# A change to a kernel

A Trainium2 kernel in raw Bass. Each change is traced through the code before it is run; then its result is given, and at the end why.

## The inputs

From the reference program:

~~~python
D_MODEL = 1024
BATCH = 1
SEQ = 1024
DEPTH = 1
MIX_WIDTH = D_MODEL
ATTN_WIDTH = MIX_WIDTH // 2
POOL_WIDTH = MIX_WIDTH - ATTN_WIDTH
N_DIFF_HEADS = 4
DIFF_HEAD_DIM = ATTN_WIDTH // N_DIFF_HEADS // 2
DIFF_V_DIM = 2 * DIFF_HEAD_DIM
POOL_WINDOWS = (2, 4, 8, 16)
N_POOL_GROUPS = len(POOL_WINDOWS)
POOL_GROUP_DIM = POOL_WIDTH // N_POOL_GROUPS
IN_WIDTH = 3 * ATTN_WIDTH + POOL_WIDTH
FF_MULTIPLE = 256
D_FF = ((8 * D_MODEL + 3 * FF_MULTIPLE - 1) // (3 * FF_MULTIPLE)) * FF_MULTIPLE
Q_BLOCK = 128
NORM_EPS = 1e-5
kernel_name = "hymba_diffattn_multiscale_pool_block"
_drawn_inputs = setup_inputs
def setup_inputs(seed: int = 0) -> dict:
    key = jax.random.key(seed)
    ks = jax.random.split(key, 14)
    f32 = jnp.float32
    def nrm(k, shape, fan_in):
        return jax.random.normal(k, shape, f32) * (fan_in ** -0.5)
    def gain(k, shape):
        return 1.0 + 0.02 * jax.random.normal(k, shape, f32)
    return {
        "x": jax.random.normal(ks[0], (BATCH, SEQ, D_MODEL), f32),
        "norm1_g": gain(ks[1], (DEPTH, D_MODEL)),
        "w_in": nrm(ks[2], (DEPTH, D_MODEL, IN_WIDTH), D_MODEL),
        "lam_qk": 0.1 * jax.random.normal(ks[3], (DEPTH, 4, DIFF_HEAD_DIM), f32),
        "subln_g": gain(ks[4], (DEPTH, DIFF_V_DIM)),
        "pool_w": nrm(ks[5], (DEPTH, N_POOL_GROUPS, POOL_GROUP_DIM, POOL_GROUP_DIM), POOL_GROUP_DIM),
        "pool_scale": gain(ks[6], (DEPTH, POOL_WIDTH)),
        "w_out": nrm(ks[7], (DEPTH, MIX_WIDTH, D_MODEL), MIX_WIDTH),
        "norm2_g": gain(ks[8], (DEPTH, D_MODEL)),
        "w_gate": nrm(ks[9], (DEPTH, D_MODEL, D_FF), D_MODEL),
        "w_up": nrm(ks[10], (DEPTH, D_MODEL, D_FF), D_MODEL),
        "w_down": nrm(ks[11], (DEPTH, D_FF, D_MODEL), D_FF),
        "final_g": gain(ks[12], (D_MODEL,)),
    }
def setup_inputs(seed=0):
    import zlib
    import numpy as np
    out = dict(_drawn_inputs(seed))
    spreads = {}
    factors = {'lam_qk': 8.0, 'subln_g': 5.884, 'pool_scale': 5.288, 'norm2_g': 5.004, 'final_g': 2.894}
    for name, (base, spread) in spreads.items():
        noise = np.random.default_rng([zlib.crc32(name.encode()), seed]).standard_normal(out[name].shape)
        drawn = base * np.exp(spread * noise) if base else spread * noise
        out[name] = __import__('jax').numpy.asarray(drawn.astype(out[name].dtype))
    for name, factor in factors.items():
        out[name] = (out[name] * factor).astype(out[name].dtype)
    return out
~~~

## The kernel

This version passes the check below. Parts that the changes do not touch are left out, as marked.

~~~python
import math
from contextlib import ExitStack
import concourse.bass as bass
from concourse import mybir
F32 = mybir.dt.float32
F32R = mybir.dt.float32r
ALU = mybir.AluOpType
ACT = mybir.ActivationFunctionType
ENG = mybir.EngineType
P = 128
BANK = 512
POOL_WINDOWS = (2, 4, 8, 16)
# ... lines 13 to 17 left out
KIB = 1024
def hybrid_block(nc, x, norm1_g, w_in, lam_qk, subln_g, pool_w, pool_scale, w_out,
                 norm2_g, w_gate, w_up, w_down, final_g, out):
    _, SEQ, D = x.shape
    HD = lam_qk.shape[2]
    VD = subln_g.shape[1]
    POOL = pool_scale.shape[1]
    G = POOL // P
    ATTN = D - POOL
    H = ATTN // VD
    FF = w_gate.shape[2]
    NT = SEQ // P
    KD = D // P
    NF = FF // P
    STEPS = NF // 2
    HALF = SEQ // 2
# ... lines 34 to 36 left out
    with ExitStack() as ctx:
# ... lines 38 to 41 left out
        R2 = R1 + 32 * KIB
        R3 = R2 + 64 * KIB
        RC = R3 + 48 * KIB
        def at(name, offset, shape, dt=F32):
            return nc.alloc_sbuf_tensor_at(name, [P, *shape], dt, offset=offset)
# ... lines 47 to 52 left out
        dn_hi = at("dn_hi", R0 + 32 * KIB, [2, D], F32R)
        dn_lo = at("dn_lo", R0 + 40 * KIB, [2, D], F32R)
        dn_raw = at("dn_raw", R0 + 48 * KIB, [2, D])
# ... lines 56 to 60 left out
        q_hi = at("q_hi", R2, [SEQ], F32R)
        q_lo = at("q_lo", R2 + 4 * KIB, [SEQ], F32R)
        k_hi = at("k_hi", R2 + 8 * KIB, [SEQ], F32R)
# ... lines 64 to 66 left out
        vT = at("vT", R2 + 24 * KIB, [SEQ])
        prob = at("prob", R2 + 28 * KIB, [2, 2, SEQ])
        attT_hi = at("attT_hi", R2 + 44 * KIB, [NT, 2 * P], F32R)
        attT_lo = at("attT_lo", R2 + 52 * KIB, [NT, 2 * P], F32R)
        o_sq = at("o_sq", R2 + 60 * KIB, [2 * P])
        o_rstd = at("o_rstd", R2 + 61 * KIB, [2 * P])
        junk = at("junk", R2 + 24 * KIB, [D])
        xn = at("xn", R2 + 28 * KIB, [2, D])
        PAD = max(POOL_WINDOWS)
        win = [at(f"win{i}", R2 + (28 + 5 * i) * KIB, [PAD + SEQ]) for i in range(2)]
        resid = [at("resid0", R2 + 38 * KIB, [SEQ]), at("resid1", R2 + 12 * KIB, [SEQ])]
        pw_raw = at("pw_raw", R2 + 16 * KIB, [G, P])
        pw_hi = at("pw_hi", R2 + 18 * KIB, [G, P], F32R)
        pw_lo = at("pw_lo", R2 + 20 * KIB, [G, P], F32R)
        res_hi = at("res_hi", R2 + 44 * KIB, [2, SEQ], F32R)
        res_lo = at("res_lo", R2 + 52 * KIB, [2, SEQ], F32R)
        x2 = at("x2", R2, [NT, D])
        h2T_lo = at("h2T_lo", R2 + 32 * KIB, [KD, SEQ], F32R)
        w_raw = at("w_raw", R3, [4, D])
        w_hi = at("w_hi", R3 + 16 * KIB, [4, D], F32R)
        w_lo = at("w_lo", R3 + 32 * KIB, [4, D], F32R)
# ... lines 88 to 91 left out
        gf_row = at("gf_row", RC + 8 * KIB, [D])
# ... lines 93 to 111 left out
        rs3 = at("rs3", small + 2080, [NT])
# ... lines 113 to 117 left out
        PS = ctx.enter_context(nc.psum_tensor("PS", [P, 8, BANK], F32))
        def bank(b):
            return PS[:, b, :]
# ... lines 121 to 127 left out
        dn_here = sem("dn_here")
# ... lines 129 to 139 left out
        res_ready, res_hi_ready, res_lo_ready = sem("res_ready"), sem("res_hi_ready"), sem("res_lo_ready")
        y_mm, y_out = sem("y_mm"), sem("y_out")
        qk_mm, qk_hi, qk_lo = sem("qk_mm"), sem("qk_hi"), sem("qk_lo")
        v_mm, v_raw = sem("v_mm"), sem("v_raw")
        s_mm, s_read, nb_ready, exp_done, att_ready = (
            sem("s_mm"), sem("s_read"), sem("nb_ready"), sem("exp_done"), sem("att_ready"))
        t_mm, t_hi, t_lo = sem("t_mm"), sem("t_hi"), sem("t_lo")
# ... lines 147 to 152 left out
        fw_hi, fw_lo, fd_hi, fd_lo = sem("fw_hi"), sem("fw_lo"), sem("fd_hi"), sem("fd_lo")
        gu_mm, silu_done, gated_ready, act_hi_ready, act_ready = (
            sem("gu_mm"), sem("silu_done"), sem("gated_ready"), sem("act_hi_ready"), sem("act_ready"))
        d_mm = sem("d_mm")
        d_free = sem("d_free")
        sq3, pow3, y_ready, out_done = sem("sq3"), sem("pow3"), sem("y_ready"), sem("out_done")
        def blk_u(g):
            return g + 1
        BLK_PW = G + 1
        def blk_qkv(h, c):
            return G + 1 + 3 * h + c + 1
        BLKS = G + 1 + 3 * H
# ... lines 165 to 183 stand in the diff
        WO_ORDER = list(range(H, KD)) + list(range(H))
        def wo_slot(n):
            return (n + 3) % 4
        block = ctx.enter_context(nc.Block())
        @block.sync
        def _(sp):
# ... lines 190 to 195 left out
            slot = [w_raw[:, c, :].rearrange("p (k n) -> p k n", k=KD) for c in range(4)]
# ... lines 197 to 224 left out
            for n, e in enumerate(WO_ORDER):
                if n == 0:
                    sp.wait_ge(wlo, blk_u(3))
                elif n < 4:
                    sp.wait_ge(wlo, blk_qkv(H - 1, wo_slot(n)))
                else:
                    sp.wait_ge(wo_lo, n - 3)
                sp.dma_start(w_raw[:, wo_slot(n), :], w_out_v[:, e, :]).then_inc(raw_here[wo_slot(n)], 16)
            sp.wait_ge(s_mm, H * NT)
# ... lines 234 to 240 stand in the diff
                cols = bass.ds(s * 2 * P + c * P, P) if not isinstance(s, int) else slice(s * 2 * P + c * P, s * 2 * P + c * P + P)
                sp.dma_start(slot[2 * c + kind], src[:, :, cols]).then_inc(raw_here[2 * c + kind], 16)
            for c in range(4):
                n = max(m for m in range(KD) if wo_slot(m) == c)
                sp.wait_ge(wo_lo, n + 1)
                load_gu(0, c // 2, c % 2)
            sp.wait_ge(o_mm, 4 * NPAIR)
            sp.dma_start(dn_raw[:, :, :], down_v[:, 0:2, :]).then_inc(dn_here, 16)
            sp.wait_ge(xn2_ready, NT)
            sp.dma_start(gf_row[:, :], final_g.rearrange("(a d) -> a d", a=1).to_broadcast([P, D])).then_inc(gf_here, 16)
            with nc.Fori(1, STEPS, engines=[ENG.SP]) as s:
                for c in range(4):
                    sp.wait_ge(fw_lo, s * 4 + (c - 3))
# ... lines 254 to 263 stand in the diff
            def link(ins):
                chain[0] += 1
                ins.then_inc(poolc, 1)
                gp.wait_ge(poolc, chain[0])
# ... lines 268 to 271 left out
            gp.wait_ge(mhalf_set, 1)
# ... lines 273 to 318 left out
            def low_dn(s):
                gp.wait_ge(fd_hi, s + 1)
                nc.gpsimd.tensor_tensor(dn_lo[:, :, :], dn_raw[:, :, :], dn_hi[:, :, :].bitcast(F32),
                                        ALU.subtract).then_inc(fd_lo, 1)
# ... lines 323 to 328 left out
            low_gu(0, 2)
            low_gu(0, 3)
            with nc.Fori(1, STEPS, engines=[ENG.Pool]) as s:
# ... lines 332 to 338 stand in the diff
                link(nc.gpsimd.tensor_scalar(ms[:, t:t + 1], ms[:, t:t + 1], 1.0 / D, NORM_EPS, ALU.mult, ALU.add))
                nc.gpsimd.tensor_tensor(rs3[:, t:t + 1], ms[:, t:t + 1], mhalf[:, 0:1], ALU.pow).then_inc(pow3, 1)
        @block.scalar
        def _(act):
            nc.scalar.preload_act_table_set("natural_log_exp_and_others")
            def split_hi(c, count):
                act.wait_ge(raw_here[c], 16 * count)
                nc.scalar.copy(w_hi[:, c, :], w_raw[:, c, :]).then_inc(whi, 1)
# ... lines 347 to 378 left out
            def u_copy(n):
                half, g = divmod(n, G)
                act.wait_ge(u_mm, n + 1)
                nc.scalar.copy(mixT[:, H + g, half * HALF:(half + 1) * HALF], bank(n % 4)).then_inc(u_raw, 1)
            def res_high(g):
                act.wait_ge(res_ready, g + 1)
                if g >= 2:
                    act.wait_ge(y_mm, 2 * (g - 1))
                nc.scalar.copy(res_hi[:, g % 2, :], resid[g % 2][:, :]).then_inc(res_hi_ready, 1)
            def y_copy(g):
                for half in range(2):
# ... lines 390 to 395 stand in the diff
            u_copy(G)
            split_hi(0, 2)
            u_copy(G + 1)
            split_hi(1, 2)
            res_high(0)
            u_copy(G + 2)
            split_hi(2, 2)
            res_high(1)
# ... lines 404 to 420 stand in the diff
                act.wait_ge(t_mm, i + 1)
                if kind == "V":
                    if h:
                        act.wait_ge(pv_mm, NPAIR * h)
                    dst = v_hi[:, k0:k0 + nb, :]
                else:
                    done = NPAIR * h + n // 2
                    if done:
                        act.wait_ge(pv_mm, done)
                    dst = attT_hi[:, k0:k0 + nb, (n % 2) * P:(n % 2 + 1) * P]
                nc.scalar.copy(dst, blocks(4 + i % 2, nb)).then_inc(t_hi, 1)
# ... lines 432 to 454 left out
            def wout_high(n):
                e, c = WO_ORDER[n], wo_slot(n)
                count = (1 if c == 3 else 1 + H) + 1 + (n >= 4)
                if n == 0:
                    act.wait_ge(v_mm, 2 * H)
                act.wait_ge(raw_here[c], 16 * count)
                nc.scalar.copy(wout_hi[:, e, :], w_raw[:, c, :]).then_inc(wo_hi, 1)
            def mix_high(t):
                if t == 0:
                    act.wait_ge(qk_mm, 4 * H)
                if t == 2:
                    act.wait_ge(v_mm, 2 * H)
                act.wait_ge(mix_ready, NPAIR * (H - 1) + t // 2 + 1)
                if t >= 4:
                    act.wait_ge(o_mm, 4 * (t // 2 - 1))
# ... lines 470 to 515 stand in the diff
                            split_hi(0, 3 + h)
                        if s == 3:
                            act.wait_ge(qk_mm, 4 * h + 4)
                            split_hi(1, 3 + h)
                        if s == 4:
                            act.wait_ge(v_mm, 2 * h + 2)
# ... lines 522 to 538 stand in the diff
            wout_high(6)
            o_rsqrt(h, 3)
            wout_high(7)
            mix_high(2)
            mix_high(3)
            def square_x2(t):
# ... lines 545 to 547 left out
                nc.scalar.activation(xn2[:, t % 2, :], x2[:, t, :], ACT.Square, accum_out=ss2[:, t:t + 1]).then_inc(sq2, 1)
            def hi_x2(t):
                for j in range(2):
                    act.wait_ge(tr2, 2 * t + j + 1)
                    act.wait_ge(mx_lo, t + 1)
                    nc.scalar.copy(h2T_hi[:, 4 * j:4 * j + 4, t * P:(t + 1) * P],
                                   blocks(4 * ((t // 2) % 2) + 2 * (t % 2) + j)).then_inc(tr2_hi, 1)
# ... lines 555 to 560 stand in the diff
            FIRST_GU = [1 + H + sum(wo_slot(n) == c for n in range(KD)) + 1 for c in range(3)] \
                + [1 + sum(wo_slot(n) == 3 for n in range(KD)) + 1]
            for p in range(NPAIR):
                square_x2(2 * p)
                square_x2(2 * p + 1)
                if p + 2 < NPAIR:
                    mix_high(2 * p + 4)
# ... lines 568 to 574 left out
            def gate_up(s, c, half, slot):
                n = 2 * c + half
                act.wait_ge(gu_mm, s * 8 + 2 * n + 1)
                if not (isinstance(s, int) and s == 0 and n < 2):
                    act.wait_ge(gated_ready, s * 4 + n - 1)
                nc.scalar.activation(silu_g[:, n % 2, :], bank(2 * half), ACT.Silu).then_inc(silu_done, 1)
                act.wait_ge(gated_ready, s * 4 + n + 1)
                nc.scalar.copy(act_hi[:, slot, c, half * HALF:(half + 1) * HALF], gated[:, n % 2, :]).then_inc(act_hi_ready, 1)
# ... lines 583 to 598 stand in the diff
            act.wait_ge(o_mm, 4 * NPAIR)
            ff_act(0, 0, first=True)
            with nc.Fori(0, STEPS // 2 - 1, engines=[ENG.Activation]) as i:
                ff_act(i * 2 + 1, 1)
                ff_act(i * 2 + 2, 0)
            ff_act(STEPS - 2, 1)
# ... lines 605 to 614 left out
        def _(ve):
# ... lines 616 to 627 left out
            def lo_x(t):
                for j in range(2):
                    ve.wait_ge(tr1_hi, 2 * t + j + 1)
                    cols = slice(t * P, (t + 1) * P)
# ... lines 632 to 668 left out
            def res_low(g):
                ve.wait_ge(res_hi_ready, g + 1)
                nc.vector.tensor_tensor(res_lo[:, g % 2, :], resid[g % 2][:, :], res_hi[:, g % 2, :].bitcast(F32),
                                        ALU.subtract).then_inc(res_lo_ready, 1)
                ve.wait_ge(res_lo_ready, g + 1)
# ... lines 674 to 679 left out
            def t_low(h, group):
                kind, n, k0, nb = group
                i = t_index(h, group)
                ve.wait_ge(t_hi, i + 1)
                if kind == "V":
                    lo, hi = v_lo[:, k0:k0 + nb, :], v_hi[:, k0:k0 + nb, :]
                else:
                    cols = slice((n % 2) * P, (n % 2 + 1) * P)
                    lo, hi = attT_lo[:, k0:k0 + nb, cols], attT_hi[:, k0:k0 + nb, cols]
                nc.vector.tensor_tensor(lo, blocks(4 + i % 2, nb), hi.bitcast(F32), ALU.subtract).then_inc(t_lo, 1)
# ... lines 690 to 703 left out
            def combine(h, s):
                n = NT * h + s
                L = (s + 1) * P
                ve.wait_ge(exp_done, 2 * n + 2)
                link(nc.vector.reciprocal(rsum[:, s % 2, :], lsum[:, s % 2, :]))
                link(nc.vector.tensor_scalar(prob[:, s % 2, 1, 0:L], prob[:, s % 2, 1, 0:L], rsum[:, s % 2, 1:2],
                                             neg_lam[:, 0:1], ALU.mult, ALU.mult))
                nc.vector.scalar_tensor_tensor(out=prob[:, s % 2, 0, 0:L], in0=prob[:, s % 2, 0, 0:L],
                                               scalar=rsum[:, s % 2, 0:1], in1=prob[:, s % 2, 1, 0:L],
                                               op0=ALU.mult, op1=ALU.add).then_inc(att_ready, 1)
            def o_norm(h, j):
                n = NPAIR * h + j
                ve.wait_ge(rstd_ready, n + 1)
                nc.vector.scalar_tensor_tensor(out=mixT[:, h, j * 2 * P:(j + 1) * 2 * P], in0=PS[:, 6, 0:2 * P],
                                               scalar=subln_c[:, 1:2], in1=o_rstd[:, :], op0=ALU.mult,
                                               op1=ALU.mult).then_inc(mix_ready, 1)
# ... lines 720 to 762 stand in the diff
                ve.wait_ge(mx_hi, t + 1)
                nc.vector.tensor_tensor(w_lo[:, t % 4, :].rearrange("p (e n) -> p e n", e=KD),
                                        mixT[:, :, t * P:(t + 1) * P],
# ... lines 766 to 775 stand in the diff
            mix_low(2)
            mix_low(3)
            def x2_norm(t):
                ve.wait_ge(pow2, t + 1)
                nc.vector.scalar_tensor_tensor(out=xn2[:, t % 2, :], in0=x2[:, t, :], scalar=rs2[:, t:t + 1],
                                               in1=g2_row[:, :], op0=ALU.mult, op1=ALU.mult).then_inc(xn2_ready, 1)
            def lo_x2(t):
                for j in range(2):
                    ve.wait_ge(tr2_hi, 2 * t + j + 1)
                    cols = slice(t * P, (t + 1) * P)
# ... lines 786 to 790 left out
            for p in range(NPAIR):
                ve.wait_ge(x2_here[p], 16)
                for i in range(2):
                    for half in range(2):
                        t = 2 * p + i
                        cols = slice(half * BANK, (half + 1) * BANK)
# ... lines 797 to 807 left out
            def gate_up(s, c, half, slot):
                n = 2 * c + half
                ve.wait_ge(gu_mm, s * 8 + (2 * n + 2))
                ve.wait_ge(silu_done, s * 4 + (n + 1))
                nc.vector.tensor_tensor(gated[:, n % 2, :], silu_g[:, n % 2, :], bank(2 * half + 1),
                                        ALU.mult).then_inc(gated_ready, 1)
                ve.wait_ge(act_hi_ready, s * 4 + (n + 1))
                cols = slice(half * HALF, (half + 1) * HALF)
                nc.vector.tensor_tensor(act_lo[:, slot, c, cols], gated[:, n % 2, :],
                                        act_hi[:, slot, c, cols].bitcast(F32), ALU.subtract).then_inc(act_ready, 1)
            def add_down(s, t, half):
                n = 2 * t + half
                cols = slice(half * BANK, (half + 1) * BANK)
                ve.wait_ge(d_mm, s * 16 + (n + 1))
                nc.vector.tensor_tensor(x2[:, t, cols], bank(4 + n % 4), x2[:, t, cols], ALU.add).then_inc(d_free, 1)
# ... lines 823 to 832 stand in the diff
                        add_down(s, t, half)
            ff_gate(0, 0, first=True)
            with nc.Fori(0, STEPS // 2 - 1, engines=[ENG.DVE]) as i:
                ff_gate(i * 2 + 1, 1)
                ff_down(i * 2)
# ... lines 838 to 842 left out
            ff_down(STEPS - 2)
            def y_norm(t):
                ve.wait_ge(pow3, t + 1)
                nc.vector.scalar_tensor_tensor(out=x2[:, t, :], in0=x2[:, t, :], scalar=rs3[:, t:t + 1],
                                               in1=gf_row[:, :], op0=ALU.mult, op1=ALU.mult).then_inc(y_ready, 1)
            ve.wait_ge(gf_here, 16)
# ... lines 849 to 864 stand in the diff
                    cols = slice(half * HALF, (half + 1) * HALF)
                    mm = three(bank(b), w_hi[:, c, ws], w_lo[:, c, ws], hT_hi[:, k, cols], hT_lo[:, k, cols],
                               k == 0, k == KD - 1)
                return mm
# ... lines 869 to 900 left out
            def y_group(g):
                if g == 0:
                    pe.wait_ge(wlo, BLK_PW)
                    pe.wait_ge(u_raw, 2 * G)
                if g >= 2:
                    pe.wait_ge(y_out, 2 * (g - 1))
                pe.wait_ge(res_lo_ready, g + 1)
                for half in range(2):
                    cols = slice(half * HALF, (half + 1) * HALF)
                    three(bank(y_bank(g, half)), pw_hi[:, g, :], pw_lo[:, g, :], res_hi[:, g % 2, cols],
                          res_lo[:, g % 2, cols], True, True).then_inc(y_mm, 1)
            def qk_part(h, n, k0=0, k1=KD):
                if k0 == 0:
                    if n < 2:
                        pe.wait_ge(wlo, blk_qkv(h, n))
# ... lines 916 to 934 stand in the diff
                if n:
                    pe.wait_ge(s_read, 2 * n)
                if s == 0:
# ... lines 938 to 944 stand in the diff
                    ks = slice(k0, k0 + w)
                    for a, b, first, last in ((q_hi, k_hi, True, False), (q_hi, k_lo, False, False),
                                              (q_lo, k_hi, False, True)):
                        for r in range(2):
                            rows = slice(r * HD, (r + 1) * HD)
                            mm = nc.tensor.matmul(PS[:, 2 * r + k0 // BANK, 0:w], a[rows, qs], b[rows, ks],
                                                  start=first, stop=last)
                mm.then_inc(s_mm, 1)
            def transposes(h, group):
                kind, n, k0, nb = group
# ... lines 955 to 969 left out
            def values(h, j):
                n = NPAIR * h + j
                if n:
                    pe.wait_ge(mix_ready, n)
                pe.wait_ge(t_lo, max(last_group(h, "T", 2 * j + 1), last_group(h, "V", 1 if j >= 2 else 0)))
                for kb in range(2 * j + 2):
                    c0 = 0 if kb <= 2 * j else P
                    mm = three(PS[:, 6, c0:2 * P], v_hi[:, kb, :], v_lo[:, kb, :], attT_hi[:, kb, c0:2 * P],
                               attT_lo[:, kb, c0:2 * P], kb == 0, kb == 2 * j + 1)
                mm.then_inc(pv_mm, 1)
            def square_sum(h, j):
                n = NPAIR * h + j
# ... lines 982 to 1030 stand in the diff
                    if p == 0:
                        pe.wait_ge(wo_lo, n + 1)
                    es = slice(e * P, (e + 1) * P)
                    for i in range(2):
                        c = (2 * p + i) % 4
                        for half in range(2):
                            cols = slice(half * BANK, (half + 1) * BANK)
                            mm = three(bank(4 * (p % 2) + 2 * i + half), w_hi[:, c, es], w_lo[:, c, es],
                                       wout_hi[:, e, cols], wout_lo[:, e, cols], n == 0, n == KD - 1)
                            if n == KD - 1:
                                mm.then_inc(o_mm, 1)
            def x2_tiles(p):
                for t in (2 * p, 2 * p + 1):
                    pe.wait_ge(xn2_ready, t + 1)
                    for j in range(2):
                        b = 4 * (p % 2) + 2 * (t % 2) + j
                        for k in range(4):
                            kk = 4 * j + k
                            tr = nc.tensor.transpose(bank(b)[:, k * P:(k + 1) * P], xn2[:, t % 2, kk * P:(kk + 1) * P],
# ... lines 1050 to 1062 stand in the diff
            values(h, 3)
            out_project(0, 4, 6)
            square_sum(h, 3)
            out_project(0, 6, 8)
# ... lines 1067 to 1084 stand in the diff
                    cols = slice(half * HALF, (half + 1) * HALF)
                    for k in range(KD):
                        ws = slice(k * P, (k + 1) * P)
                        mm = three(bank(2 * half + kind), w_hi[:, slot, ws], w_lo[:, slot, ws],
                                   h2T_hi[:, k, cols], h2T_lo[:, k, cols], k == 0, k == KD - 1)
                    mm.then_inc(gu_mm, 1)
            def ff_gate(s):
# ... lines 1092 to 1098 stand in the diff
                    ts = slice(t * P, (t + 1) * P)
                    for half in range(2):
                        n = 2 * t + half
                        pe.wait_ge(d_free, s * 16 + (n + 1))
# ... lines 1103 to 1113 stand in the diff
            gate_up(0, 1, 1)
            with nc.Fori(0, STEPS // 2 - 1, engines=[ENG.PE]) as i:
                ff_gate(i * 2 + 1)
                ff_down(i * 2, 0)
                ff_gate(i * 2 + 2)
                ff_down(i * 2 + 1, 1)
            ff_gate(STEPS - 2)
# ... lines 1121 to 1127 stand in the diff
    import numpy as _np
    import concourse.bacc as _bacc
    from concourse import mybir as _mybir
# ... lines 1131 to 1142 left out
~~~

## The check

Each version is built for the chip and then run in the instruction-level simulator with its race detector on. The run must end, and the outputs must be finite and agree with the reference within bounds. A version can fail by a data race, a semaphore race, a deadlock, NaN or inf, wrong values, a read of memory that it has not written, or a refusal by the build. The simulator fills memory that was never written with NaN and refuses most reads of bytes that still belong to an earlier tile. The race detector takes semaphore waits and drains, with what follows from them, as order. Queue order serves between TensorE's matmuls and transposes, except in the row-tile case below; on another engine it does not order a compute instruction's write after an earlier compute instruction's read, whatever the distance. It also counts as data races, when nothing orders them, two engines on one PSUM bank and 32-partition quadrant, reads included; two matmuls from different row tiles of one tiling mode into one bank and quadrant; and two Pool instructions in which different Q7 cores both read or both write the same 16 partitions, the cores being counted from each operand's start partition. A wait on an engine's compute instruction covers its earlier compute instructions. Most reads of SBUF or PSUM bytes last written under another tensor's name are refused, padding included.

## Change 1, to the kernel above

~~~diff
--- before.py
+++ after.py
@@ -165,19 +165,25 @@
         def t_groups(qt):
             n = qt + 1
             return [("T", qt, k0, min(4, n - k0)) for k0 in range(0, n, 4)]
-        T_OF_STEP = {2: t_groups(0), 3: t_groups(1) + [("V", 0, 0, 4)], 4: t_groups(2), 5: t_groups(3) + [("V", 1, 4, 4)],
-                     6: t_groups(4), 7: t_groups(5), 8: t_groups(6), 9: t_groups(7)}
-        T_ORDER = [g for s in range(2, 10) for g in T_OF_STEP[s]]
-        T_PER_HEAD = len(T_ORDER)
-        assert T_PER_HEAD % 2 == 0
+        V0, V1 = ("V", 0, 0, 4), ("V", 1, 4, 4)
+        def t_of_step(h, s):
+            groups = t_groups(s - 2) if s >= 2 else []
+            if s == 1:
+                groups = [V0]
+            if s == V1_STEP[h]:
+                groups = groups + [V1]
+            return groups
+        V1_STEP = [4] * (H - 1) + [7]
+        T_SEQ = [(h, g) for h in range(H) for s in range(NT + 2) for g in t_of_step(h, s)]
         def t_index(h, group):
-            return h * T_PER_HEAD + T_ORDER.index(group)
+            return T_SEQ.index((h, group))
         def last_group(h, kind, n):
-            return max(t_index(h, g) for g in T_ORDER if g[0] == kind and g[1] == n) + 1
+            return max(i for i, (head, g) in enumerate(T_SEQ) if head == h and g[0] == kind and g[1] == n) + 1
         def tr1_bank(t, j):
             return 4 + 2 * (t % 2) + j
-        QK_BANK = (7, 2, 3, 7)
-        V_BANK = (7, 1)
+        QK_BANK = (7, 0, 3, 7)
+        def v_bank(h, half):
+            return 1 if half and h + 1 < H else 7
         def y_bank(g, half):
             return ((6, 1), (4, 5))[g % 2][half]
         NPAIR = NT // 2
@@ -234,7 +240,7 @@
             for i in range(NT // 2):
                 if i == 2:
                     sp.wait_ge(pv_mm, H * NPAIR)
-                    sp.wait_ge(t_mm, H * T_PER_HEAD)
+                    sp.wait_ge(t_mm, len(T_SEQ))
                 sp.dma_start(x2[:, 2 * i:2 * i + 2, :], xt[:, 2 * i:2 * i + 2, :]).then_inc(x2_here[i], 16)
             def load_gu(s, c, kind):
                 src = (gate_v, up_v)[kind]
@@ -254,10 +260,14 @@
                     load_gu(s, c // 2, c % 2)
                 sp.wait_ge(fd_lo, s)
                 sp.dma_start(dn_raw[:, :, :], down_v[:, bass.ds(s * 2, 2), :]).then_inc(dn_here, 16)
-            for t in range(NT):
+            for t in range(NT - 1):
                 sp.wait_ge(y_ready, t + 1)
                 sp.dma_start(out[0, t * P:(t + 1) * P, :], x2[:, t, :]).then_inc(out_done, 16)
-            sp.wait_ge(out_done, 16 * NT)
+            for half in range(2):
+                cols = slice(half * BANK, (half + 1) * BANK)
+                sp.wait_ge(y_ready, NT + half)
+                sp.dma_start(out[0, (NT - 1) * P:NT * P, cols], x2[:, NT - 1, cols]).then_inc(out_done, 16)
+            sp.wait_ge(out_done, 16 * (NT + 1))
         @block.gpsimd
         def _(gp):
             chain = [0]
@@ -332,7 +342,9 @@
                 for c in range(4):
                     low_gu(s, c)
                 low_dn(s - 1)
-            low_dn(STEPS - 1)
+            gp.wait_ge(fd_hi, STEPS)
+            nc.gpsimd.tensor_tensor(w_lo[:, 0:2, :], dn_raw[:, :, :], w_hi[:, 0:2, :].bitcast(F32),
+                                    ALU.subtract).then_inc(fd_lo, 1)
             for t in range(NT):
                 gp.wait_ge(sq3, 2 * t + 2)
                 link(nc.gpsimd.tensor_tensor(ms[:, t:t + 1], ss3[:, 2 * t:2 * t + 1], ss3[:, 2 * t + 1:2 * t + 2], ALU.add))
@@ -390,6 +402,10 @@
                     act.wait_ge(y_mm, 2 * g + half + 1)
                     nc.scalar.activation(mixT[:, H + g, half * HALF:(half + 1) * HALF], bank(y_bank(g, half)),
                                          ACT.Copy, scale=pscale_c[:, g:g + 1]).then_inc(y_out, 1)
+            def qk_high(h, n):
+                act.wait_ge(qk_mm, 4 * h + n + 1)
+                dst = (q_hi, k_hi)[n % 2]
+                nc.scalar.copy(dst[:, (n // 2) * HALF:(n // 2 + 1) * HALF], bank(QK_BANK[n])).then_inc(qk_hi, 1)
             act.wait_ge(xn_ready, NT)
             for n in range(G):
                 u_copy(n)
@@ -404,17 +420,15 @@
             u_copy(G + 3)
             act.wait_ge(lam_ready, 1)
             nc.scalar.activation(lam_exp[:, :], lam_sum[:, :], ACT.Exp).then_inc(lam_a, 1)
+            qk_high(0, 0)
             y_copy(0)
+            res_high(2)
             y_copy(1)
-            def qk_high(h, n):
-                act.wait_ge(qk_mm, 4 * h + n + 1)
-                dst = (q_hi, k_hi)[n % 2]
-                nc.scalar.copy(dst[:, (n // 2) * HALF:(n // 2 + 1) * HALF], bank(QK_BANK[n])).then_inc(qk_hi, 1)
             def v_copy(h, half):
                 act.wait_ge(v_mm, 2 * h + half + 1)
                 if h:
                     act.wait_ge(t_mm, last_group(h - 1, "V", half))
-                nc.scalar.copy(vT[:, half * HALF:(half + 1) * HALF], bank(V_BANK[half])).then_inc(v_raw, 1)
+                nc.scalar.copy(vT[:, half * HALF:(half + 1) * HALF], bank(v_bank(h, half))).then_inc(v_raw, 1)
             def t_high(h, group):
                 kind, n, k0, nb = group
                 i = t_index(h, group)
@@ -470,46 +484,44 @@
                 nc.scalar.copy(w_hi[:, t % 4, :].rearrange("p (e n) -> p e n", e=KD),
                                mixT[:, :, t * P:(t + 1) * P]).then_inc(mx_hi, 1)
             act.wait_ge(eps_set, 1)
-            qk_high(0, 0)
-            res_high(2)
-            res_high(3)
-            y_copy(2)
             for h in range(H):
                 if h:
-                    for g in T_OF_STEP[8]:
+                    for g in t_of_step(h - 1, 8):
                         t_high(h - 1, g)
                     o_square(h - 1, 2)
                 qk_high(h, 1)
                 if h:
-                    for g in T_OF_STEP[9]:
+                    for g in t_of_step(h - 1, 9):
                         t_high(h - 1, g)
                     o_rsqrt(h - 1, 2)
                 else:
-                    y_copy(3)
+                    res_high(3)
+                    y_copy(2)
                 for s in range(NT):
-                    for g in T_OF_STEP.get(s, []):
-                        if g[0] == "T":
-                            t_high(h, g)
+                    if s >= 2:
+                        for g in t_of_step(h, s):
+                            if not (g == V1 and s == 7):
+                                t_high(h, g)
                     exps(h, s)
                     if s == 0:
                         v_copy(h, 0)
                         if h:
                             o_square(h - 1, 3)
+                        else:
+                            y_copy(3)
                     if s == 1:
                         qk_high(h, 2)
                         if h:
                             o_rsqrt(h - 1, 3)
+                        t_high(h, V0)
                     if s == 2:
                         qk_high(h, 3)
-                    if s == 3:
+                    if s == (3 if h + 1 < H else 6):
                         v_copy(h, 1)
                     if s in (4, 6):
                         o_square(h, (s - 4) // 2)
                     if s in (5, 7):
                         o_rsqrt(h, (s - 5) // 2)
-                    for g in T_OF_STEP.get(s, []):
-                        if g[0] == "V":
-                            t_high(h, g)
                     if h + 1 < H:
                         if s == 2:
                             act.wait_ge(qk_mm, 4 * h + 3)
@@ -522,17 +534,24 @@
                             split_hi(2, 3 + h)
                         if s == 7:
                             qk_high(h + 1, 0)
-                    elif s >= 4:
-                        wout_high(s - 4)
-                        if s >= 6:
-                            mix_high(s - 6)
+                    else:
+                        if s == 5:
+                            mix_high(0)
+                        if s == 6:
+                            mix_high(1)
+                            wout_high(0)
+                        if s == 7:
+                            t_high(h, V1)
+                            wout_high(1)
             h = H - 1
-            for g in T_OF_STEP[8]:
+            for g in t_of_step(h, 8):
                 t_high(h, g)
+            wout_high(2)
             o_square(h, 2)
+            wout_high(3)
+            for g in t_of_step(h, 9):
+                t_high(h, g)
             wout_high(4)
-            for g in T_OF_STEP[9]:
-                t_high(h, g)
             o_rsqrt(h, 2)
             wout_high(5)
             o_square(h, 3)
@@ -555,6 +574,10 @@
             def gu_high(s, c):
                 act.wait_ge(raw_here[c], (s + FIRST_GU[c]) * 16)
                 nc.scalar.copy(w_hi[:, c, :], w_raw[:, c, :]).then_inc(fw_hi, 1)
+            def dn_high_last():
+                act.wait_ge(dn_here, 16 * STEPS)
+                act.wait_ge(gu_mm, 8 * (STEPS - 1) + 4)
+                nc.scalar.copy(w_hi[:, 0:2, :], dn_raw[:, :, :]).then_inc(fd_hi, 1)
             def dn_high(s):
                 act.wait_ge(dn_here, s * 16 + 16)
                 nc.scalar.copy(dn_hi[:, :, :], dn_raw[:, :, :]).then_inc(fd_hi, 1)
@@ -583,16 +606,19 @@
             def ff_act(s, slot, first=False, last=False):
                 for c in range(2):
                     for half in range(2):
-                        gate_up(s, c, half, slot)
                         if first and c == 0 and half == 0:
                             hi_x2(NT - 2)
                             hi_x2(NT - 1)
                             gu_high(0, 2)
                             gu_high(0, 3)
+                        gate_up(s, c, half, slot)
                     if not last:
                         act.wait_ge(gu_mm, s * 8 + (4 * c + 4))
                         gu_high(s + 1, 2 * c)
                         gu_high(s + 1, 2 * c + 1)
+                if last:
+                    dn_high_last()
+                    return
                 if not first:
                     act.wait_ge(d_mm, s * 16)
                 dn_high(s)
@@ -720,43 +746,45 @@
             ve.wait_ge(pads_set, 2)
             ve.wait_ge(cnt_set, PAD)
             pooling(0)
-            for g in range(1, G):
-                pooling(g)
-                res_low(g - 1)
-            res_low(G - 1)
+            pooling(1)
+            res_low(0)
+            pooling(2)
+            res_low(1)
+            pooling(3)
             ve.wait_ge(lam_a, 1)
             link(nc.vector.tensor_scalar(neg_lam[:, 1:2], lam_exp[:, 1:2], -LAMBDA_INIT, None, ALU.add))
             link(nc.vector.tensor_tensor(neg_lam[:, 0:1], neg_lam[:, 1:2], lam_exp[:, 0:1], ALU.subtract))
             ve.wait_ge(mask_set, 1)
             qk_low(0, 0)
+            res_low(2)
             for h in range(H):
                 if h:
                     combine(h - 1, NT - 1)
-                    for g in T_OF_STEP[8]:
+                    for g in t_of_step(h - 1, 8):
                         t_low(h - 1, g)
                 qk_low(h, 1)
                 if h:
-                    for g in T_OF_STEP[9]:
+                    for g in t_of_step(h - 1, 9):
                         t_low(h - 1, g)
                     o_norm(h - 1, 2)
+                else:
+                    res_low(3)
                 for s in range(NT):
                     mask_max(h, s)
                     if s:
                         combine(h, s - 1)
-                    for g in T_OF_STEP.get(s, []):
-                        if g[0] == "T":
+                    if s >= 2:
+                        for g in t_of_step(h, s):
                             t_low(h, g)
                     if s == 1:
                         qk_low(h, 2)
                         if h:
                             o_norm(h - 1, 3)
+                        t_low(h, V0)
                     if s == 2:
                         qk_low(h, 3)
                     if s in (5, 7):
                         o_norm(h, (s - 5) // 2)
-                    for g in T_OF_STEP.get(s, []):
-                        if g[0] == "V":
-                            t_low(h, g)
                     if s == NT - 1 and h + 1 < H:
                         qk_low(h + 1, 0)
             def mix_low(t):
@@ -766,10 +794,10 @@
                                         w_hi[:, t % 4, :].bitcast(F32).rearrange("p (e n) -> p e n", e=KD),
                                         ALU.subtract).then_inc(mx_lo, 1)
             h = H - 1
+            combine(h, NT - 1)
             mix_low(0)
             mix_low(1)
-            combine(h, NT - 1)
-            for g in T_OF_STEP[8] + T_OF_STEP[9]:
+            for g in t_of_step(h, 8) + t_of_step(h, 9):
                 t_low(h, g)
             o_norm(h, 2)
             o_norm(h, 3)
@@ -823,10 +851,10 @@
             def ff_gate(s, slot, first=False):
                 for c in range(2):
                     for half in range(2):
-                        gate_up(s, c, half, slot)
                         if first and c == 0 and half == 0:
                             lo_x2(NT - 2)
                             lo_x2(NT - 1)
+                        gate_up(s, c, half, slot)
             def ff_down(s):
                 for t in range(NT):
                     for half in range(2):
@@ -849,16 +877,22 @@
             for t in range(NT):
                 for half in range(2):
                     add_down(STEPS - 1, t, half)
-                if t >= 2:
-                    y_norm(t - 2)
-            y_norm(NT - 2)
-            y_norm(NT - 1)
+                if t:
+                    y_norm(t - 1)
+            for half in range(2):
+                cols = slice(half * BANK, (half + 1) * BANK)
+                ve.wait_ge(pow3, NT)
+                nc.vector.scalar_tensor_tensor(out=x2[:, NT - 1, cols], in0=x2[:, NT - 1, cols],
+                                               scalar=rs3[:, NT - 1:NT], in1=gf_row[:, cols], op0=ALU.mult,
+                                               op1=ALU.mult).then_inc(y_ready, 1)
         @block.tensor
         def _(pe):
             def three(dst, a_hi, a_lo, b_hi, b_lo, start, stop):
                 nc.tensor.matmul(dst, a_hi, b_hi, start=start, stop=False)
                 nc.tensor.matmul(dst, a_hi, b_lo, start=False, stop=False)
                 return nc.tensor.matmul(dst, a_lo, b_hi, start=False, stop=stop)
+            Q_PARTS = {3: (0, 2), 4: (2, 3), 5: (3, 5), 6: (5, 6), 7: (6, 8)}
+            V_PARTS = {4: (0, 3), 5: (3, 6), 6: (6, 8)}
             def project(b, c, half, k0=0, k1=KD):
                 for k in range(k0, k1):
                     ws = slice(k * P, (k + 1) * P)
@@ -916,19 +950,25 @@
                     if n == 0 and h:
                         pe.wait_ge(qk_lo, 4 * h)
                     if n == 1 and h:
+                        pe.wait_ge(s_read, 2 * NT * h - 1)
+                    if n == 2 and h:
                         pe.wait_ge(s_read, 2 * NT * h)
                     if n == 3:
                         pe.wait_ge(v_raw, 2 * h + 1)
                 mm = project(QK_BANK[n], n % 2, n // 2, k0, k1)
                 if k1 == KD:
                     mm.then_inc(qk_mm, 1)
-            def v_group(h, half):
+            def v_part(h, half, k0=0, k1=KD):
                 if half == 0:
                     pe.wait_ge(wlo, blk_qkv(h, 2))
                     pe.wait_ge(qk_lo, 4 * h + 1)
+                elif v_bank(h, half) == 7 and k0 == 0:
+                    pe.wait_ge(qk_lo, 4 * h + 4)
                 elif h == 0:
                     pe.wait_ge(y_out, 2 * G)
-                project(V_BANK[half], 2, half).then_inc(v_mm, 1)
+                mm = project(v_bank(h, half), 2, half, k0, k1)
+                if k1 == KD:
+                    mm.then_inc(v_mm, 1)
             def scores(h, s):
                 n = NT * h + s
                 L = (s + 1) * P
@@ -938,7 +978,8 @@
                     pe.wait_ge(qk_lo, 4 * h + 2)
                 if s == 4:
                     pe.wait_ge(qk_lo, 4 * h + 4)
-                    pe.wait_ge(v_raw, 2 * h + 2)
+                    if v_bank(h, 1) == 1:
+                        pe.wait_ge(v_raw, 2 * h + 2)
                 qs = slice(s * P, (s + 1) * P)
                 for k0 in range(0, L, BANK):
                     w = min(BANK, L - k0)
@@ -982,49 +1023,53 @@
                 pe.wait_ge(osq_ready, n + 1)
                 nc.tensor.matmul(PS[:, 6, 2 * P:4 * P], ones[:, :], o_sq[:, :], start=True, stop=True).then_inc(ss_mm, 1)
             pe.wait_ge(ones_set, 1)
+            qk_part(0, 0)
             y_group(0)
             y_group(1)
-            qk_part(0, 0)
-            y_group(2)
             for h in range(H):
                 if h:
                     qk_part(h, 1, 0, KD // 2)
-                    for g in T_OF_STEP[8]:
+                    for g in t_of_step(h - 1, 8):
                         transposes(h - 1, g)
                     values(h - 1, 2)
                     qk_part(h, 1, KD // 2, KD)
-                    for g in T_OF_STEP[9]:
+                    for g in t_of_step(h - 1, 9):
                         transposes(h - 1, g)
                     square_sum(h - 1, 2)
                 else:
                     qk_part(h, 1)
-                    y_group(3)
+                    y_group(2)
                 for s in range(NT):
                     scores(h, s)
-                    if s == 3:
-                        v_group(h, 1)
-                    for g in T_OF_STEP.get(s, []):
-                        if g[0] == "T":
-                            transposes(h, g)
+                    if s >= 2:
+                        for g in t_of_step(h, s):
+                            if not (g == V1 and s == 7):
+                                transposes(h, g)
                     if s == 0:
-                        v_group(h, 0)
+                        v_part(h, 0)
                         if h:
                             values(h - 1, 3)
+                        else:
+                            y_group(3)
                     if s == 1:
                         qk_part(h, 2)
                         if h:
                             square_sum(h - 1, 3)
+                        transposes(h, V0)
                     if s == 2:
                         qk_part(h, 3)
-                    if s >= 4 and h + 1 < H:
-                        qk_part(h + 1, 0, 2 * (s - 4), 2 * (s - 3))
+                    if h + 1 < H:
+                        if s == 3:
+                            v_part(h, 1)
+                        if s in Q_PARTS:
+                            qk_part(h + 1, 0, *Q_PARTS[s])
+                    elif s in V_PARTS:
+                        v_part(h, 1, *V_PARTS[s])
                     if s in (4, 6):
                         values(h, (s - 4) // 2)
                     if s in (5, 7):
                         square_sum(h, (s - 5) // 2)
-                    for g in T_OF_STEP.get(s, []):
-                        if g[0] == "V":
-                            transposes(h, g)
+            transposes(H - 1, V1)
             def out_project(p, n0, n1):
                 for n in range(n0, n1):
                     e = WO_ORDER[n]
@@ -1050,13 +1095,13 @@
                                                      ident[:, :])
                         tr.then_inc(tr2, 1)
             h = H - 1
+            for g in t_of_step(h, 8):
+                transposes(h, g)
+            values(h, 2)
             pe.wait_ge(s_read, 2 * NT * H)
             pe.wait_ge(mx_lo, 2)
-            for g in T_OF_STEP[8]:
-                transposes(h, g)
-            values(h, 2)
             out_project(0, 0, 2)
-            for g in T_OF_STEP[9]:
+            for g in t_of_step(h, 9):
                 transposes(h, g)
             square_sum(h, 2)
             out_project(0, 2, 4)
@@ -1067,18 +1112,18 @@
             for p in range(1, NPAIR):
                 pe.wait_ge(mx_lo, 2 * p + 2)
                 if p == 1:
-                    pe.wait_ge(t_lo, H * T_PER_HEAD)
+                    pe.wait_ge(t_lo, len(T_SEQ))
                     pe.wait_ge(mix_ready, H * NPAIR)
                 else:
                     pe.wait_ge(tr2_lo, 4 * (p - 1))
                 out_project(p, 0, 4)
                 x2_tiles(p - 1)
                 out_project(p, 4, 8)
-            def gate_up(s, c, half):
+            def gate_up(s, c, half, kinds=range(2)):
                 n = 2 * c + half
                 if not (isinstance(s, int) and s == 0 and n < 2):
                     pe.wait_ge(gated_ready, s * 4 + (n - 1))
-                for kind in range(2):
+                for kind in kinds:
                     slot = 2 * c + kind
                     if half == 0:
                         pe.wait_ge(fw_lo, s * 4 + (slot + 1))
@@ -1092,7 +1137,7 @@
                 for c in range(2):
                     for half in range(2):
                         gate_up(s, c, half)
-            def ff_down(s, slot):
+            def ff_down(s, slot, hi=dn_hi, lo=dn_lo):
                 pe.wait_ge(act_ready, s * 4 + 4)
                 pe.wait_ge(fd_lo, s + 1)
                 for t in range(NT):
@@ -1103,11 +1148,12 @@
                         cols = slice(half * BANK, (half + 1) * BANK)
                         for c in range(2):
                             mm = three(bank(4 + n % 4), act_hi[:, slot, c, ts], act_lo[:, slot, c, ts],
-                                       dn_hi[:, c, cols], dn_lo[:, c, cols], c == 0, c == 1)
+                                       hi[:, c, cols], lo[:, c, cols], c == 0, c == 1)
                         mm.then_inc(d_mm, 1)
             pe.wait_ge(tr2_lo, 4 * (NPAIR - 1))
-            gate_up(0, 0, 0)
+            gate_up(0, 0, 0, (0,))
             x2_tiles(NPAIR - 1)
+            gate_up(0, 0, 0, (1,))
             pe.wait_ge(d_free, 4)
             gate_up(0, 0, 1)
             gate_up(0, 1, 0)
@@ -1121,7 +1167,7 @@
             ff_down(STEPS - 3, 0)
             ff_gate(STEPS - 1)
             ff_down(STEPS - 2, 1)
-            ff_down(STEPS - 1, 0)
+            ff_down(STEPS - 1, 0, w_hi, w_lo)
 _INS = ["x", "norm1_g", "w_in", "lam_qk", "subln_g", "pool_w", "pool_scale", "w_out",
         "norm2_g", "w_gate", "w_up", "w_down", "final_g"]
 def kernel(**inputs):
~~~

### Trace

1. Hunks in diff order.
   - T_SEQ replaces T_ORDER: V0 moves to step 1, V1 to step 4 (step 7 for the last head). QK_BANK becomes (7,0,3,7), and v_bank gives bank 1 or 7.
   - SP: x2 load waits on len(T_SEQ). The last output row goes out in halves.
   - Pool: the last down split writes w_lo[:,0:2].
   - Act: qk_high is moved up; res_high(2), res_high(3), y_copy(2) and y_copy(3) move; V0, V1, mix_high and wout_high are re-placed; dn_high_last writes w_hi[:,0:2]; gate_up moves after hi_x2.
   - DVE: res_low(2) and res_low(3) move into the qk_low sequence; T/V order; combine before mix_low; y_norm halves.
   - PE: qk_part(0,0) first; y_group(2) and y_group(3) later; v_part in pieces; bank 0 for n=1; the last ff_down reads w_hi and w_lo.

2. T_SEQ. H=4 and NT=8. Per head there are T groups 1,1,1,1,2,2,2,2 = 12 plus V0 and V1 = 14, so the length is 56. Head 0 order is V0 (i=0), T0 (1), T1 (2), T2 (3), V1 (4), and so on. PE, Act and DVE each issue step 1's V0 before step 2's T0. Steps 8 and 9 of head h-1 come before head h's V0. In the last head, V1 is last of step 7. PE issues it right after the loop, Act at s==7 after exps, and DVE within s==7. The order agrees on all three.

3. Can the last head's V1 deadlock? DVE at s=7 waits for t_hi of V1. Act reaches it after exps(3,7), which needs mask_max(3,7), already issued, and o_rsqrt(3,1), which needs PE's square_sum(3,1). That needs o_square(3,1) from Act s=6. None of these needs DVE's o_norm(3,1). There is no cycle.

4. The last down projection. D_FF=2816, so NF=22 and STEPS=11. dn_high_last waits `gu_mm >= 8*10+4 = 84`, so all reads of slots 0 and 1 in step 10 are finished. Pool's read of w_hi for low_gu precedes fw_lo, then PE, then gu_mm. Pool's write of w_lo waits `fd_hi >= 11`, which follows that same gu_mm wait. PE waits `fd_lo >= 11`. Shapes are [P,2,1024] on both sides, with the same names. act_hi slot 0 at s=10 was read by ff_down(8); Act's dn_high(9) already waited d_mm 144. Sound.

5. Output halves. y_norm(0..6) gives y_ready 7, and the halves give 8 and 9. SP waits NT+0=8 and NT+1=9. There are nine DMAs, so out_done 16*9 matches.

6. Bank 0 for QK n=1. For h>0 it waits s_read 16h-1, and bank 0 belongs to score row r=0. The reader lines are left out; if r=0 is read first, this suffices. Scores at s==0 wait `qk_lo >= 4*h+2`, so bank 0 has been read out again by then. For h=0 the u copies of bank 0 are covered by y_group(0)'s `u_raw` 8. Bank 7 for qk_part(0,0): the u projections of half 1 already needed hT_lo of all tiles, so the transposes in bank 7 have been read.

7. Where do the residuals live now that res_high(3) and res_low(3) are later? `resid[1]` is at R2+12 KiB, 4 KiB long, and holds g=3. The q/k/v tensors run q_hi R2, q_lo +4, k_hi +8, then three lines left out, then vT +24. k_lo, v_hi and v_lo must be those three, which is 12 KiB in 12 KiB. The likely order puts k_lo at +12, on top of resid1.
   A test by elimination: the earlier PE order ran y_group(3) after qk_part(0,1) while reading pw_lo at +20, so k_lo half 0 at +20 would have collided there. At +12 the old DVE order was safe, since res_low(3) ended before qk_low(0,0). The offset is inferred, not printed.

8. Run head 0 with that offset. Act: `qk_high(h, 1)`, then `res_high(3)`, which reads resid1 once `res_ready >= 4` and `y_mm >= 4`. DVE: `qk_low(h, 1)`, then `res_low(3)`. qk_low(0,1) follows qk_hi 2 and writes k_lo[0:512], bytes +12 to +14 KiB. After qk_hi 2, Act's read of resid1 and DVE's write of the same bytes are both free to go. The printed lines put no semaphore between res_high(3) and qk_low(0,1): res_hi_ready 4 is waited on only inside res_low(3), after the write. DVE then reads resid1 in res_low(3) after k_lo has overwritten its first half. This is a data race, followed by a read under another name.

9. A second place: the bank of the moved y_group(3). `y_bank(3, 0)` is 4 and half 1 is 5. PE at s=0 does scores(0,0), v_part(0,0), y_group(3). Act at s=0 does exps(0,0), v_copy(0,0), then y_copy(3), which reads banks 4 and 5. PE at s=1 does scores(0,1), qk_part(0,2), transposes(0,V0). V0 has i=0, and t_high and t_low read `blocks(4 + i % 2, nb)`, so it is written to bank 4.

10. What orders that transpose after y_copy(3)? scores(0,1) waits s_read 2, set by readers of scores(0,0), before y_copy(3) on Act. qk_part(0,2) shows no h=0 wait on y_out. V0 needs v_raw 1, from v_copy(0,0), which is also before y_copy(3). The first printed `y_out` 2*G wait is in v_part(0,1) at s==3. Earlier, y_copy(3) stood ahead of exps(0,0), and the first transpose came at step 2. Transposes' own wait lines are left out; unless they name y_out, PE writes bank 4 while Act reads it. The Trainium skill's PSUM page states that a TensorE write and a ScalarE read of one bank and quadrant at once are a collision that hardware does not arbitrate.

11. Other aliases. v_hi and v_lo over pw_hi and pw_lo: V0's t_high and t_low follow t_mm, issued after y_group(3), so the reads are covered. attT over res_hi is first written at step 2, also after y_group(3). prob slot 1 over resid0: res_low(2) precedes the loop and waits on its own semaphore.

12. y counts. res_high(2) waits y_mm 2, and y_group(2) waits y_out 2 and res_lo_ready 3. y_group(3) waits y_out 4 and res_lo_ready 4. Act and DVE supply each beforehand; no cycle.

13. Tail order. mix_high(0) at Act s=5 waits mix_ready 13 from o_norm(3,0), after o_rsqrt(3,0), issued just before. wout_high(0) at s=6 waits v_mm 8, which PE finishes at s=6. out_project(0,0,2) needs wo_lo 2 and mx_lo 2, both reachable.

14. Weighing. The new FF and tail pieces close. Two places in head 0 stay open: resid1 under k_lo, met first, and bank 4 between y_copy(3) and V0's transpose. Both are unordered accesses by two engines. The first also leads to a read of overwritten bytes, but Act's read stands directly behind qk_high(0,1), so the race is expected to be reported before it. Each rests partly on lines left out, yet they fail independently. The forecast is a data race.

Verdict before the run: it fails with a data race (chance of passing: 17 in 100).

### Result

The version failed with a data race.

~~~text
RaceCondition: Single-core race (core 0)
WRITE(k_lo_66) without proper synchronization with prior op READ(resid1_80) which is Activation instruction #51, but this WRITE is only synchronized with Activation instructions through #50.
Prior Instruction I-610 : ACT TensorCopy wait:S[y_mm]>=4 out=[dt.float32r@res_hi_84_set+1024:[[2048, 128], [1, 1024]]] in=[dt.float32@resid1_80_set:[[1024, 128], [1, 1024]]]  update:S[res_hi_ready]++1
Current Instruction I-1639 : DVE TensorTensor wait:S[qk_hi]>=2 out=[dt.float32r@k_lo_66_set:[[1024, 128], [1, 512]]] in=[dt.float32@PS_set:[[4096, 128], [1, 512]], dt.float32@k_hi_65_set:[[1024, 128], [1, 512]]] op=AluOpType.subtract  update:S[qk_lo]++1
~~~

## Trying a fix

Step 8 found this: instruction #51, I-610, is `res_high(3)` reading `resid1`, and I-1639 is `qk_low(0, 1)` writing `k_lo[0:512]` after `qk_hi` 2 alone. Both residual reads must precede that write. The open bank 4 order of steps 9 and 10 is mended too.

~~~diff
--- before.py
+++ after.py
@@ -485,4 +485,5 @@
                                mixT[:, :, t * P:(t + 1) * P]).then_inc(mx_hi, 1)
             act.wait_ge(eps_set, 1)
+            res_high(3)
             for h in range(H):
                 if h:
@@ -496,5 +497,4 @@
                     o_rsqrt(h - 1, 2)
                 else:
-                    res_high(3)
                     y_copy(2)
                 for s in range(NT):
@@ -758,4 +758,5 @@
             qk_low(0, 0)
             res_low(2)
+            res_low(3)
             for h in range(H):
                 if h:
@@ -768,6 +769,4 @@
                         t_low(h - 1, g)
                     o_norm(h - 1, 2)
-                else:
-                    res_low(3)
                 for s in range(NT):
                     mask_max(h, s)
@@ -1056,4 +1055,6 @@
                         if h:
                             square_sum(h - 1, 3)
+                        else:
+                            pe.wait_ge(y_out, 2 * G)
                         transposes(h, V0)
                     if s == 2:
~~~

`res_low(3)` waits for `res_hi_ready` 4 and for its own `res_lo_ready` 4, so both reads of `resid1` end before `qk_low(0, 1)`. `res_high(3)` needs only `res_ready` 4 and `y_mm` 4, both supplied earlier. The `y_out` 8 wait needs `y_copy(3)`, whose matmuls PE has already issued, so no cycle appears. The main risk is another fault in left-out lines that the first race hid, such as the early reuse of bank 0. Chance of passing: 77 in 100.

The patched version passed the check.

The run confirms that ordering both `resid1` reads before `qk_low(0, 1)` cures the reported race; the patched version was not run on a chip. It adds more order than needed for that race: by the printed waits, moving `res_low(3)` alone would do, since it waits for `res_hi_ready` 4; that version was not run. The patch gives up the places behind `qk_high(0, 1)` and `qk_low(0, 1)` that the change gave the residual calls, though `res_low(3)` still stands behind `qk_low(0, 0)`, later than in the passing kernel. The `y_out` wait rests on left-out lines, and no run tested it alone.

## Why change 1 failed

The deciding rule is the stated check's: a wait on an engine's compute instruction covers that instruction and its earlier compute instructions, not the next. In the passing kernel `res_low(G - 1)`, with its two waits, protected these bytes before `qk_low(0, 0)`. A chip is harmed too (not run): in program order DVE subtracts `res_hi` from `k_lo` values in 512 columns. The Trainium skill's overview page calls unsynchronised concurrent access a hazard.

The trace in hindsight. Steps 7 and 8 decided it. Step 7 rested on an inferred offset, which the message bears out.

Step 14 goes too far in "Both are unordered accesses by two engines". Only the first pair is shown to be. For bank 4 the printed lines show no order, but those of `transposes` are left out, and one of them may order it, as step 10 allowed. The passing run cannot settle this, because the patched version adds a `y_out` wait there.

The recounted numbers hold: 14 groups per head and 56 in all, `gu_mm` 84, `d_mm` 144, nine output DMAs, `mix_ready` 13. Steps 6, 10 and 11 also leaned on left-out lines.

To carry over. When a change delays the last readers of a buffer, list every tensor placed over its bytes. For each first write there, check that a wait or an explicit drain ahead of it, its own or an earlier one on its engine, directly or through other waits, covers the delayed read itself and not merely the instruction issued just before it.
